# A change to a kernel

A Trainium2 kernel in Tile for eight cores. Each change is traced through the code before it is run; then its result is given, and at the end why.

## The inputs

From the reference program:

~~~python
D_MODEL = 1024
BATCH = 1
SEQ = 512
DEPTH = 1
HEAD_DIM = 64
D_MIX = D_MODEL
SWA_WIDTH = D_MIX // 2
MOBA_WIDTH = D_MIX - SWA_WIDTH
SWA_Q_HEADS = SWA_WIDTH // HEAD_DIM
SWA_KV_HEADS = 2
SWA_KV_WIDTH = SWA_KV_HEADS * HEAD_DIM
MOBA_HEADS = MOBA_WIDTH // HEAD_DIM
N_HEADS_TOTAL = SWA_Q_HEADS + MOBA_HEADS
WINDOW = 128
SWA_BLOCK = 128
MOBA_BLOCK = 256
MOBA_TOPK = 3
MOBA_QCHUNK = 32
NUM_BUCKETS = 32
MAX_DISTANCE = 1024
PLE_DIM = 256
RMS_EPS = 1e-6
IN_SPLITS = (SWA_WIDTH, SWA_KV_WIDTH, SWA_KV_WIDTH, SWA_WIDTH,
             MOBA_WIDTH, MOBA_WIDTH, MOBA_WIDTH, MOBA_WIDTH)
IN_COLS = sum(IN_SPLITS)
kernel_name = "hybrid_swa_sink_moba_t5bias_ple"
_drawn_inputs = setup_float32
def setup_float32(seed: int = 0) -> dict:
    key = jax.random.key(0)
    ks = jax.random.split(key, 12)
    f32 = jnp.float32
    return {
        "x": jax.random.normal(ks[0], (BATCH, SEQ, D_MODEL), f32),
        "p": jax.random.normal(ks[1], (DEPTH, BATCH, SEQ, PLE_DIM), f32),
        "norm_in": 1.0 + 0.02 * jax.random.normal(ks[2], (DEPTH, D_MODEL), f32),
        "w_in": jax.random.normal(ks[3], (DEPTH, D_MODEL, IN_COLS), f32) * D_MODEL ** -0.5,
        "sinks": 0.5 * jax.random.normal(ks[4], (DEPTH, SWA_Q_HEADS), f32),
        "rel_bias": 0.5 * jax.random.normal(ks[5], (NUM_BUCKETS, N_HEADS_TOTAL), f32),
        "w_out": jax.random.normal(ks[6], (DEPTH, D_MIX, D_MODEL), f32) * D_MIX ** -0.5,
        "ple_norm": 1.0 + 0.02 * jax.random.normal(ks[7], (DEPTH, D_MODEL), f32),
        "w_ple_gate": jax.random.normal(ks[8], (DEPTH, D_MODEL, D_MODEL), f32) * D_MODEL ** -0.5,
        "w_ple_proj": jax.random.normal(ks[9], (DEPTH, PLE_DIM, D_MODEL), f32) * (0.5 * PLE_DIM ** -0.5),
        "final_norm": 1.0 + 0.02 * jax.random.normal(ks[10], (D_MODEL,), f32),
    }
def setup_float32(seed=0):
    import zlib
    import numpy as np
    out = dict(_drawn_inputs(seed))
    spreads = {}
    factors = {'norm_in': 8.0,
     'sinks': 54.619,
     'ple_norm': 64.0,
     'final_norm': 8.539,
     'p': 7.411,
     'w_ple_gate': 8.0,
     'w_ple_proj': 7.444}
    for name, (base, spread) in spreads.items():
        noise = np.random.default_rng([zlib.crc32(name.encode()), seed]).standard_normal(out[name].shape)
        drawn = base * np.exp(spread * noise) if base else spread * noise
        out[name] = __import__('jax').numpy.asarray(drawn.astype(out[name].dtype))
    for name, factor in factors.items():
        out[name] = (out[name] * factor).astype(out[name].dtype)
    return out
def setup_inputs():
    return {k: jnp.asarray(v).astype(jnp.bfloat16) for k, v in setup_float32(0).items()}
~~~

## The kernel

This version passes the check below.

~~~python
import math
import numpy as np
import ml_dtypes
import concourse.bass as bass
import concourse.tile as tile
from concourse import mybir
from concourse.kernels.custom_comms.operand import get_peer_info
from concourse.libnrt import PhysicalAddress, logical_to_physical_core_id
F32 = mybir.dt.float32
BF = mybir.dt.bfloat16
F16 = mybir.dt.float16
F32R = mybir.dt.float32r
ALU = mybir.AluOpType
ACTF = mybir.ActivationFunctionType
AX = mybir.AxisListType
GROUPS = [list(range(8))]
NEG = -1.0e30
EPS = 1e-6
MS = 1.0 / 64.0
def input_shard_spec():
    return {}
def _bucket(d):
    n = max(int(d), 0)
    if n < 16:
        return n
    v = np.float32(np.log(np.float32(n) / np.float32(16))) / np.float32(math.log(1024 / 16)) * np.float32(16)
    return min(16 + int(v), 31)
def _onehots():
    oh = np.zeros((33, 1024), np.float32)
    for y in range(640):
        d = 511 - y
        if d >= 0:
            oh[_bucket(d), y] = 1.0
        else:
            oh[32, y] = NEG
    for y in range(384):
        d = 255 - y
        if 0 <= d < 128:
            oh[_bucket(d), 640 + y] = 1.0
        else:
            oh[32, 640 + y] = NEG
    return oh.astype(ml_dtypes.bfloat16)
def _consts():
    c = np.zeros((128, 256), np.float32)
    c[:, 0:128] = np.eye(128)
    c[:, 128:256] = np.eye(128)[::-1]
    return c.astype(ml_dtypes.bfloat16)
def kernel(tc, ins, outs):
    nc = tc.nc
    x = ins["x"][0]
    p = ins["p"][0][0]
    w_in = ins["w_in"][0]
    w_out = ins["w_out"][0]
    w_gate = ins["w_ple_gate"][0]
    w_proj = ins["w_ple_proj"][0]
    out = outs[0][0]
    oh_d = nc.inline_tensor(_onehots(), "bias_onehot")
    cst_d = nc.inline_tensor(_consts(), "const_mats")
    rv_d = nc.dram_tensor("rv_scratch", [1024], BF)
    engs = {mybir.EngineType.PE, mybir.EngineType.Activation, mybir.EngineType.DVE,
            mybir.EngineType.Pool, mybir.EngineType.SP}
    with (
        tc.sbuf_pool(name="sb", bufs=1) as sb,
        tc.sbuf_pool(name="att", bufs=2) as att,
        tc.psum_pool(name="ps", bufs=1) as ps,
        tc.manual_schedule(engines=engs),
    ):
        def bank(i, shape, dt, name):
            return ps.tile(shape, dt, name=name, tag="b%d" % i)
        def warm(b_, n_, w=512):
            w_ = bank(b_, [128, 512], F32, "wrm")
            for _ in range(n_):
                nc.tensor.matmul(w_[:, 0:w], zt[:, 0:128], zt[:, 0:w], start=True, stop=True)
        def hold(dma, after):
            tc.add_manual_dep(dma.ins, after.ins.name, mybir.DependencyInfo(mybir.DependencyClass.Sync, mybir.DependencyReason.DATA), reason="keep the DMA engines free for the exchange")
        tab = sb.tile([33, 16], BF, name="tab")
        nc.vector.memset(tab[:], 1.0)
        zt = sb.tile([128, 512], BF, name="zt")
        nc.vector.memset(zt[:], 0.0)
        tl = sb.tile([128, 1], F32, name="tl")
        nc.scalar.activation(tl[:], zt[:, 0:1], ACTF.Exp)
        nc.scalar.dma_start(out=tab[0:32, :], in_=ins["rel_bias"][:, :])
        oh = sb.tile([33, 1024], BF, name="oh")
        nc.scalar.dma_start(out=oh[:], in_=oh_d[:, :])
        gg = sb.tile([16, 128], BF, name="gg")
        nc.gpsimd.dma_start(out=gg[0:8, :], in_=ins["norm_in"][0].rearrange("(k p) -> k p", p=128))
        nc.gpsimd.dma_start(out=gg[8:16, :], in_=ins["ple_norm"][0].rearrange("(k p) -> k p", p=128))
        cst = sb.tile([128, 256], BF, name="cst")
        nc.sync.dma_start(out=cst[:], in_=cst_d[:, :])
        xs = sb.tile([128, 4, 1024], BF, name="xs")
        for t in range(4):
            nc.sync.dma_start(out=xs[:, t, :], in_=x[t * 128:(t + 1) * 128, :])
        pid = nc.sync.partition_id()
        warm(7, 6)
        ident = cst[:, 0:128]
        anti = cst[:, 128:256]
        pidg = nc.gpsimd.partition_id()
        tc2 = sb.tile([33, 2], BF, name="tc2")
        nc.gpsimd.tensor_copy(out=tc2[:].rearrange("p (s o) -> p s o", o=1),
                              in_=tab[:].rearrange("p (s h) -> p s h", s=2)[:, :, bass.ds(pidg, 1)])
        id32 = sb.tile([128, 128], F32, name="id32")
        nc.gpsimd.tensor_copy(out=id32[:], in_=ident)
        id16 = sb.tile([128, 128], F16, name="id16")
        nc.gpsimd.tensor_copy(out=id16[:], in_=ident)
        mhalf = sb.tile([128, 4], F32, name="mhalf")
        nc.gpsimd.memset(mhalf[:], -0.5)
        sel = sb.tile([4, 4, 128], F32R, name="sel")
        nc.gpsimd.tensor_copy(out=sel[:], in_=ident[0:4, 0:4].unsqueeze(2).broadcast_to([4, 4, 128]))
        idm = sb.tile([32, 32], BF, name="idm")
        nc.gpsimd.tensor_scalar(out=idm[:], in0=cst[0:32, 0:32], scalar1=MS, scalar2=None, op0=ALU.mult)
        sink = sb.tile([128, 8], BF, name="sink")
        nc.gpsimd.dma_start(out=sink[:], in_=ins["sinks"][0:1, :].broadcast_to([128, 8]))
        W = sb.tile([128, 8, 8, 64], BF, name="W")
        SEG = [(0, 1), (1280, 1), (512, 4), (1792, 1), (768, 1), (2816, 1), (640, 4), (2304, 1)]
        def load_w(s):
            o, dv = SEG[s]
            h = pid if dv == 1 else pid // 4
            nc.sync.dma_start(
                out=W[:, :, s, :],
                in_=w_in[:, o:o + 512 // dv].rearrange("(k p) c -> p k c", p=128)[:, :, bass.ds(h * 64, 64)],
            )
        TB = sb.tile([128, 512], BF, name="TB")
        TS = sb.tile([128, 257], BF, name="TS")
        rvc = sb.tile([128, 8], F32, name="rvc")
        rv = sb.tile([8, 128], BF, name="rv")
        wo = sb.tile([128, 8, 1024], BF, name="wo")
        wg = sb.tile([128, 8, 1024], BF, name="wg")
        wp = sb.tile([128, 2, 1024], BF, name="wp")
        xm = sb.tile([32, 2, 1024], BF, name="xm")
        pm = sb.tile([32, 2, 256], BF, name="pm")
        fn = sb.tile([128, 256], BF, name="fn")
        xg = sb.tile([128, 8, 512], F16, name="xg")
        ss = sb.tile([128, 5], F32, name="ss")
        sqj = sb.tile([128, 1024], BF, name="sqj")
        sqj2 = sb.tile([128, 1024], BF, name="sqj2")
        rm = sb.tile([128, 4], F32, name="rm")
        r1 = sb.tile([128, 4], F32, name="r1")
        rh = sb.tile([128, 4], F32, name="rh")
        rT = sb.tile([4, 128], F32R, name="rT")
        rbc = sb.tile([128, 512], F32, name="rbc")
        gf = sb.tile([128, 16], F32, name="gf")
        xt = [bank(k, [128, 2, 512], BF, "xt%d" % k) for k in range(4)]
        def xpose(t, ks=range(8)):
            for k in ks:
                nc.tensor.transpose(xt[k // 2][:, k % 2, t * 128:(t + 1) * 128], xs[:, t, k * 128:(k + 1) * 128], ident)
        def sq_act(t, c0, c1, o):
            nc.scalar.activation(sqj[:, c0:c1], xs[:, t, c0:c1], ACTF.Square, accum_out=ss[:, o:o + 1])
        def sq_dve(t, c0, c1, o):
            nc.vector.scalar_tensor_tensor(
                out=sqj2[:, c0:c1], in0=xs[:, t, c0:c1], scalar=1.0, in1=xs[:, t, c0:c1],
                op0=ALU.mult, op1=ALU.mult, accum_out=ss[:, o:o + 1])
        xpose(0)
        sq_act(0, 0, 1024, 0)
        sq_dve(1, 0, 1024, 1)
        xpose(1)
        rvp = bank(6, [128, 8], F32, "rvp")
        for j in range(8):
            h = 1 if j < 5 else 0
            nc.tensor.matmul(rvp[:, j:j + 1], oh[:, j * 128:(j + 1) * 128], tc2[:, h:h + 1], start=(j == 0), stop=True, skip_group_check=True)
        gps = bank(4, [128, 16], BF, "gps")
        nc.tensor.transpose(gps[:], gg[:], ident[0:16, 0:16])
        nc.vector.tensor_copy(out=rvc[:], in_=rvp[:])
        nc.vector.tensor_copy(out=gf[:], in_=gps[:])
        xpose(2, range(0, 5))
        rvt = bank(5, [8, 128], F32, "rvt")
        nc.tensor.transpose(rvt[:], rvc[:], id32[:])
        nc.vector.tensor_copy(out=rv[:], in_=rvt[:])
        xpose(2, range(5, 8))
        sq_act(2, 0, 1024, 2)
        xpose(3)
        sq_dve(3, 0, 512, 3)
        sq_act(3, 512, 1024, 4)
        warm(7, 3)
        for s in range(3):
            load_w(s)
        nc.sync.dma_start(out=rv_d[:].rearrange("(a b) -> a b", a=8), in_=rv[:])
        for s in range(3, 5):
            load_w(s)
        rva = rv_d[:]
        nc.sync.dma_start(out=TB[:], in_=bass.AP(rva.tensor, 0, [[1, 128], [1, 512]]))
        nc.sync.dma_start(out=TS[:, 0:256], in_=bass.AP(rva.tensor, 640, [[1, 128], [1, 256]]))
        for s in range(5, 8):
            load_w(s)
        for k in range(0, 8, 4):
            for h in range(2):
                nc.sync.dma_start(
                    out=wo[h * 64:(h + 1) * 64, k:k + 4],
                    in_=w_out[h * 512 + k * 64:h * 512 + (k + 4) * 64, :].rearrange("(s p) n -> p s n", p=64),
                )
        nc.sync.dma_start(out=xm[:], in_=x.rearrange("(c n) f -> n c f", c=2)[bass.ds(pid * 32, 32)])
        nc.sync.dma_start(out=pm[:], in_=p.rearrange("(c n) f -> n c f", c=2)[bass.ds(pid * 32, 32)])
        for q in range(4):
            nc.sync.dma_start(
                out=fn[q * 32:(q + 1) * 32, :],
                in_=ins["final_norm"][q * 256:(q + 1) * 256].unsqueeze(0).broadcast_to([32, 256]),
            )
        gates = []
        for k in range(8):
            gates.append(nc.sync.dma_start(out=wg[:, k, :], in_=w_gate[k * 128:(k + 1) * 128, :]))
        for k in range(2):
            nc.sync.dma_start(out=wp[:, k, :], in_=w_proj[k * 128:(k + 1) * 128, :])
        KO = [0, 2, 1, 3, 4, 6, 5, 7]
        for n_, k in enumerate(KO):
            src = xt[k // 2][:, k % 2, :]
            if k in (0, 1, 6):
                nc.scalar.activation(xg[:, k, :], src, ACTF.Copy, scale=gf[:, k:k + 1])
            else:
                nc.vector.tensor_scalar(out=xg[:, k, :], in0=src, scalar1=gf[:, k:k + 1], scalar2=None, op0=ALU.mult)
            if n_ == 1:
                nc.vector.tensor_tensor(out=ss[:, 3:4], in0=ss[:, 3:4], in1=ss[:, 4:5], op=ALU.add)
                nc.vector.tensor_scalar(out=rm[:], in0=ss[:, 0:4], scalar1=1.0 / 1024, scalar2=EPS, op0=ALU.mult, op1=ALU.add)
                nc.gpsimd.tensor_tensor(out=r1[:], in0=rm[:], in1=mhalf[:], op=ALU.pow)
                nc.gpsimd.tensor_copy(out=TS[:, 256:257], in_=sink[:, bass.ds(pidg, 1)])
        qT = sb.tile([128, 512], F16, name="qT")
        kT = sb.tile([128, 512], F16, name="kT")
        qps = bank(4, [128, 512], F32, "qps")
        kps = [bank(5, [128, 256], F32, "kps0"), bank(7, [128, 256], F32, "kps1")]
        for k in KO:
            nc.tensor.matmul(qps[:], W[:, k, 0:2, :].rearrange("p a b -> p (a b)"), xg[:, k, :], start=(k == KO[0]), stop=(k == KO[-1]))
            if k == KO[-2]:
                rtp = bank(6, [4, 128], F32, "rtp")
                nc.tensor.transpose(rtp[:], r1[:], id32[:])
                nc.vector.tensor_copy(out=rT[:], in_=rtp[:])
        rbp = bank(0, [128, 512], F32, "rbp")
        for t in range(4):
            nc.tensor.matmul(rbp[:, t * 128:(t + 1) * 128], sel[:, t, :], rT[:], start=True, stop=True)
        nc.scalar.copy(rbc[:], rbp[:])
        for c in range(2):
            for k in KO:
                nc.tensor.matmul(kps[c][:], W[:, k, 2:4, :].rearrange("p a b -> p (a b)"), xg[:, k, c * 256:(c + 1) * 256], start=(k == KO[0]), stop=(k == KO[-1]))
        nc.vector.tensor_scalar(out=rh[:], in0=r1[:], scalar1=0.5 * MS, scalar2=None, op0=ALU.mult)
        f1 = sb.tile([128, 32], F32, name="f1")
        fold = sb.tile([128, 4, 32], F32, name="fold")
        nc.vector.tensor_reduce(f1[:], ident.rearrange("p (b m) -> p m b", m=32), axis=AX.X, op=ALU.add)
        nc.gpsimd.tensor_copy(out=fold[:], in_=f1[:].unsqueeze(1).broadcast_to([128, 4, 32]))
        def evac_q(c):
            cs = slice(c * 256, (c + 1) * 256)
            nc.vector.scalar_tensor_tensor(out=qT[:, cs], in0=qps[:, cs], scalar=0.125, in1=rbc[:, cs], op0=ALU.mult, op1=ALU.mult)
        def evac_k(c):
            cs = slice(c * 256, (c + 1) * 256)
            nc.vector.tensor_tensor(out=kT[:, cs], in0=kps[c][:], in1=rbc[:, cs], op=ALU.mult)
        v = sb.tile([128, 4, 128], F16, name="v")
        g = sb.tile([128, 4, 128], F32, name="g")
        th = sb.tile([128, 4, 128], F32, name="th")
        sg = sb.tile([128, 4, 128], F32, name="sg")
        vgp = {}
        def proj(c, s, tl_=(0, 1)):
            if 0 in tl_:
                vgp[c, s] = bank(s // 2 - 2, [128, 2, 128], F32, "vg%d%d" % (c, s))
            for t in tl_:
                for k in range(8):
                    nc.tensor.matmul(
                        vgp[c, s][:, t, :], xg[:, k, (2 * c + t) * 128:(2 * c + t + 1) * 128],
                        W[:, k, s:s + 2, :].rearrange("p a b -> p (a b)"),
                        start=(k == 0 and t == 0), stop=(k == 7), skip_group_check=True,
                    )
        def half(c):
            return slice(2 * c, 2 * c + 2)
        def v_evac(c):
            nc.vector.tensor_tensor(out=v[:, half(c)], in0=vgp[c, 6][:], in1=rh[:, half(c)].unsqueeze(2).broadcast_to([128, 2, 128]), op=ALU.mult)
        def g_evac(c):
            nc.vector.tensor_tensor(out=g[:, half(c)], in0=vgp[c, 4][:], in1=r1[:, half(c)].unsqueeze(2).broadcast_to([128, 2, 128]), op=ALU.mult)
        def g_tanh(c):
            nc.scalar.activation(th[:, half(c)], g[:, half(c)], ACTF.Tanh, scale=0.5)
        def g_silu(c):
            nc.vector.scalar_tensor_tensor(out=sg[:, half(c)], in0=th[:, half(c)], scalar=1.0, in1=g[:, half(c)], op0=ALU.add, op1=ALU.mult)
        mixT = [sb.tile([128, 256], F16, name="mixT%d" % c) for c in range(2)]
        st = {}
        def lo_(i):
            return 0 if i else 128
        def scores(i):
            n = 128 * (i + 1)
            lo = lo_(i)
            Sa = bank(2 + 2 * (i % 2), [128, 257], F32, "Sa%d" % i)
            Sb = bank(3 + 2 * (i % 2), [128, 512], F32, "Sb%d" % i)
            nc.tensor.matmul(Sa[:, lo:257], anti, TS[:, lo:257], start=True, stop=False)
            nc.tensor.matmul(Sa[:, lo:256], qT[0:64, i * 128:(i + 1) * 128], kT[0:64, 128 * (i - 1) + lo:128 * (i + 1)], start=False, stop=True)
            nc.tensor.matmul(Sb[:, 0:n], anti, TB[:, 512 - n:512], start=True, stop=False)
            nc.tensor.matmul(Sb[:, 0:n], qT[64:128, i * 128:(i + 1) * 128], kT[64:128, 0:n], start=False, stop=True)
            st[i] = dict(Sa=Sa, Sb=Sb)
            st[i]["nm"] = att.tile([128, 2], F32, name="nm")
            st[i]["sums"] = att.tile([128, 2], F32, name="sums")
        def max_a(i):
            nc.vector.tensor_reduce(st[i]["nm"][:, 0:1], st[i]["Sa"][:, lo_(i):257], axis=AX.X, op=ALU.max, negate=True)
        def max_b(i):
            nc.vector.tensor_reduce(st[i]["nm"][:, 1:2], st[i]["Sb"][:, 0:128 * (i + 1)], axis=AX.X, op=ALU.max, negate=True)
        def exp_a(i):
            d, lo = st[i], lo_(i)
            d["Pa"] = att.tile([128, 257], F16, name="Pa")
            nc.scalar.activation(d["Pa"][:, lo:257], d["Sa"][:, lo:257], ACTF.Exp, bias=d["nm"][:, 0:1], accum_out=d["sums"][:, 0:1])
        def exp_b(i):
            d, n = st[i], 128 * (i + 1)
            d["Pb"] = att.tile([128, 512], F16, name="Pb")
            nc.scalar.activation(d["Pb"][:, 0:n], d["Sb"][:, 0:n], ACTF.Exp, bias=d["nm"][:, 1:2], accum_out=d["sums"][:, 1:2])
        def ptrans(i):
            d = st[i]
            j0 = 0 if i else 1
            PT = bank(6 + i % 2, [128, 6, 128], F16, "PT%d" % i)
            for j in range(j0, 2):
                nc.tensor.transpose(PT[:, j, :], d["Pa"][:, j * 128:(j + 1) * 128], id16[:])
            for j in range(i + 1):
                nc.tensor.transpose(PT[:, 2 + j, :], d["Pb"][:, j * 128:(j + 1) * 128], id16[:])
            d["PT"] = PT
        def pt_copy(i, act=False):
            d = st[i]
            j0, PT = (0 if i else 1), d["PT"]
            d["PTs"] = att.tile([128, 6, 128], F16, name="PTs")
            if act:
                nc.scalar.copy(d["PTs"][:, j0:3 + i, :], PT[:, j0:3 + i, :])
            else:
                nc.vector.tensor_copy(out=d["PTs"][:, j0:3 + i, :], in_=PT[:, j0:3 + i, :])
        def recip(i):
            d = st[i]
            d["rs"] = att.tile([128, 2], F32, name="rs")
            nc.vector.reciprocal(out=d["rs"][:], in_=d["sums"][:])
        def scale_gate(i):
            c = i // 2
            if i % 2 == 0:
                st["sgr", c] = att.tile([128, 4, 64], F32, name="sgr")
            h = 2 * (i % 2)
            nc.gpsimd.tensor_tensor(
                out=st["sgr", c][:, h:h + 2, :], in0=sg[:, i, :].rearrange("p (s d) -> p s d", s=2),
                in1=st[i]["rs"][:].unsqueeze(2).broadcast_to([128, 2, 64]), op=ALU.mult)
        def pv(i):
            d, c = st[i], i // 2
            PTs = d["PTs"]
            j0 = 0 if i else 1
            if i % 2 == 0:
                st["O", c] = bank(6, [128, 4, 64], F32, "O%d" % c)
            O = st["O", c]
            h = 2 * (i % 2)
            for j in range(j0, 2):
                nc.tensor.matmul(O[:, h, :], PTs[:, j, :], v[:, i - 1 + j, 0:64], start=(j == j0), stop=(j == 1), skip_group_check=True)
            for j in range(i + 1):
                nc.tensor.matmul(O[:, h + 1, :], PTs[:, 2 + j, :], v[:, j, 64:128], start=(j == 0), stop=(j == i), skip_group_check=True)
        def mix_(c):
            st["mix", c] = att.tile([128, 256], F16, name="mix")
            nc.vector.tensor_tensor(out=st["mix", c][:].rearrange("p (s d) -> p s d", s=4), in0=st["O", c][:], in1=st["sgr", c][:], op=ALU.mult)
        def mtrans(c):
            mT = bank(7, [128, 256], F16, "mT%d" % c)
            for i in range(2):
                nc.tensor.transpose(mT[:, i * 128:(i + 1) * 128], st["mix", c][:, i * 128:(i + 1) * 128], id16[:])
            st["last", c] = nc.vector.tensor_copy(out=mixT[c][:], in_=mT[:])
        mA = [sb.tile([128, 8, 32], F16, name="mA%d" % c) for c in range(2)]
        ev = [sb.tile([128, 8, 256], BF, name="ev%d" % c) for c in range(2)]
        yb = [sb.tile([128, 256], BF, name="yb%d" % c) for c in range(2)]
        pmT = sb.tile([128, 2, 2, 32], BF, name="pmT")
        s2 = {}
        def ple_t():
            pT2 = bank(2, [128, 2, 2, 32], BF, "pT2")
            for c in range(2):
                for k in range(2):
                    nc.tensor.transpose(pT2[:, c, k, :], pm[:, c, k * 128:(k + 1) * 128], ident[0:32, 0:32])
            nc.vector.tensor_copy(out=pmT[:], in_=pT2[:])
        def ple_mm(k):
            if k == 0:
                s2["pp"] = bank(2, [128, 2, 256], F32, "pp")
            for c in range(2):
                for q in range(4):
                    nc.tensor.matmul(s2["pp"][q * 32:(q + 1) * 32, c, :], pmT[:, c, k, :], wp[:, k, q * 256:(q + 1) * 256],
                                     start=(k == 0 and c == 0), stop=(k == 1), skip_group_check=True)
        def out_mm(c):
            px = bank(4 + c, [128, 256], F32, "px%d" % c)
            for q in range(4):
                nc.tensor.matmul(px[q * 32:(q + 1) * 32, :], idm[:], xm[:, c, q * 256:(q + 1) * 256], start=True, stop=False)
            for s in range(8):
                for q in range(4):
                    nc.tensor.matmul(px[q * 32:(q + 1) * 32, :], mA[c][:, s, :], wo[:, s, q * 256:(q + 1) * 256], start=False, stop=(s == 7))
            s2[c] = dict(px=px)
        def out_ev(c):
            px = s2[c]["px"]
            x1h = att.tile([128, 256], F16, name="x1h")
            nc.vector.tensor_copy(out=x1h[:], in_=px[:])
            sq2 = att.tile([128, 2], F32, name="sq2")
            junk = att.tile([128, 256], BF, name="junk")
            nc.scalar.activation(junk[:], x1h[:], ACTF.Square, accum_out=sq2[:, 0:1])
            s2[c].update(sq2=sq2, junk=junk, x1h=x1h)
        def norm(c):
            d = s2[c]
            x1p = bank(3, [128, 2, 128], F16, "x1p%d" % c)
            for j in range(2):
                nc.tensor.transpose(x1p[:, j, :], d["x1h"][:, j * 128:(j + 1) * 128], id16[:])
            d["x1T"] = att.tile([128, 2, 4, 32], F16, name="x1T")
            g2v = gf[:, 8:16].rearrange("p (q j) -> p j q", j=2).unsqueeze(3).broadcast_to([128, 2, 4, 32])
            nc.vector.tensor_tensor(out=d["x1T"][:], in0=x1p[:].rearrange("p j (q r) -> p j q r", q=4), in1=g2v, op=ALU.mult)
            fp = bank(c, [128, 1], F32, "fpa%d" % c)
            nc.tensor.matmul(fp[:], fold[:].rearrange("p a b -> p (a b)"), d["sq2"][:, 0:1], start=True, stop=True)
            rm2 = att.tile([128, 1], F32, name="rm2")
            nc.vector.tensor_scalar(out=rm2[:], in0=fp[:], scalar1=4.0 / 1024, scalar2=EPS / 1024, op0=ALU.mult, op1=ALU.add)
            d["r2"] = att.tile([128, 1], F32, name="r2")
            nc.gpsimd.tensor_tensor(out=d["r2"][:], in0=rm2[:], in1=mhalf[:, 0:1], op=ALU.pow)
        def gate(c, ks):
            d = s2[c]
            if ks[0] == 0:
                d["pg"] = bank(6 + c, [128, 256], F32, "pg%d" % c)
            for k in ks:
                for q in range(4):
                    nc.tensor.matmul(d["pg"][q * 32:(q + 1) * 32, :], d["x1T"][:, k % 2, k // 2, :], wg[:, k, q * 256:(q + 1) * 256], start=(k == 0), stop=(k == 7))
        def gate_tanh(c):
            d = s2[c]
            d["tg"] = att.tile([128, 256], F32, name="tg")
            nc.scalar.activation(d["tg"][:], d["pg"][:], ACTF.Tanh, scale=d["r2"][:])
        def fin_u(c):
            d = s2[c]
            d["u"] = att.tile([128, 256], F32, name="u")
            nc.vector.scalar_tensor_tensor(out=d["u"][:], in0=d["tg"][:], scalar=1.0, in1=s2["pp"][:, c, :], op0=ALU.add, op1=ALU.mult)
        def fin_y(c):
            d = s2[c]
            d["y"] = att.tile([128, 256], F32, name="y")
            nc.vector.scalar_tensor_tensor(out=d["y"][:], in0=d["u"][:], scalar=0.5 * MS, in1=d["px"][:], op0=ALU.mult, op1=ALU.add)
            nc.scalar.activation(d["junk"][:], d["y"][:], ACTF.Square, accum_out=d["sq2"][:, 1:2])
        def fin_r(c):
            d = s2[c]
            fq = bank(c, [128, 1], F32, "fpb%d" % c)
            nc.tensor.matmul(fq[:], fold[:].rearrange("p a b -> p (a b)"), d["sq2"][:, 1:2], start=True, stop=True)
            rm3 = att.tile([128, 1], F32, name="rm3")
            nc.vector.tensor_scalar(out=rm3[:], in0=fq[:], scalar1=4.0 / 4096, scalar2=EPS / 4096, op0=ALU.mult, op1=ALU.add)
            d["r3"] = att.tile([128, 1], F32, name="r3")
            nc.gpsimd.tensor_tensor(out=d["r3"][:], in0=rm3[:], in1=mhalf[:, 0:1], op=ALU.pow)
        def fin_o(c):
            d = s2[c]
            nc.vector.scalar_tensor_tensor(out=yb[c][:], in0=d["y"][:], scalar=d["r3"][:], in1=fn[:], op0=ALU.mult, op1=ALU.mult)
        def place(arm, r):
            lg = arm.logical - arm.logical % 8 + r
            return PhysicalAddress.from_phys(logical_to_physical_core_id(lg, arm.node_id_4), node_id=arm.node_id_4)
        def link(arm, r):
            return get_peer_info(place(arm, r), place(arm, 0))
        def to_root(arm, cc, c):
            r = arm.logical % 8
            to = link(arm, r)
            cc.remote_dma(ev[c][:, r, :], yb[c][:], remote_sem=cc.sems[2 + c], pid=to.peer_pid,
                          routing_id=to.peer_routing_id, dma_engine_mask=to.peer_dma_mask)
        ov = out.rearrange("(c r p) f -> c p r f", c=2, p=32)
        evac_q(0)
        evac_q(1)
        evac_k(0)
        scores(0)
        max_a(0)
        max_b(0)
        exp_a(0)
        exp_b(0)
        scores(1)
        max_a(1)
        max_b(1)
        exp_a(1)
        exp_b(1)
        evac_k(1)
        proj(0, 4)
        g_evac(0)
        g_tanh(0)
        proj(0, 6, (0,))
        ptrans(0)
        pt_copy(0)
        g_silu(0)
        recip(0)
        scale_gate(0)
        proj(0, 6, (1,))
        ptrans(1)
        pt_copy(1, act=True)
        recip(1)
        scale_gate(1)
        v_evac(0)
        scores(2)
        max_a(2)
        exp_a(2)
        pv(0)
        pv(1)
        mix_(0)
        max_b(2)
        exp_b(2)
        scores(3)
        max_a(3)
        exp_a(3)
        max_b(3)
        proj(1, 4)
        mtrans(0)
        hold(gates[2], st["last", 0])
        with tc.collective(replica_groups=GROUPS, shared_outs=[t[:] for t in mA + ev], sems=4) as cc:
            cc.remote_dma_broadcast_einops(mA[0][:], mixT[0][:], remote_sem=cc.sems[0], rearrange="R p (S t) -> S p R t")
            g_evac(1)
            proj(1, 6, (0,))
            ptrans(2)
            pt_copy(2)
            recip(2)
            exp_b(3)
            recip(3)
            g_tanh(1)
            g_silu(1)
            scale_gate(2)
            scale_gate(3)
            proj(1, 6, (1,))
            ptrans(3)
            v_evac(1)
            pt_copy(3)
            cc.wait_inc(cc.sems[0], 16, acquire=[mA[0][:]])
            out_mm(0)
            pv(2)
            pv(3)
            mix_(1)
            ple_t()
            mtrans(1)
            hold(gates[6], st["last", 1])
            cc.remote_dma_broadcast_einops(mA[1][:], mixT[1][:], remote_sem=cc.sems[1], rearrange="R p (S t) -> S p R t")
            out_ev(0)
            warm(0, 3)
            norm(0)
            warm(1, 3)
            cc.wait_inc(cc.sems[1], 16, acquire=[mA[1][:]])
            out_mm(1)
            out_ev(1)
            gate(0, range(8))
            gate_tanh(0)
            norm(1)
            ple_mm(0)
            gate(1, range(8))
            gate_tanh(1)
            ple_mm(1)
            fin_u(0)
            fin_y(0)
            fin_r(0)
            fin_u(1)
            fin_y(1)
            fin_o(0)
            for arm in tc.SwitchCoreId([mybir.EngineType.Pool], n=256):
                to_root(arm, cc, 0)
            fin_r(1)
            fin_o(1)
            for arm in tc.SwitchCoreId([mybir.EngineType.Pool, mybir.EngineType.SP, mybir.EngineType.Activation], n=256):
                to_root(arm, cc, 1)
                if arm.logical % 8 == 0:
                    for c in range(2):
                        cc.wait_inc(cc.sems[2 + c], sum(bin(link(arm, r).peer_dma_mask).count("1") for r in range(8)), acquire=[ev[c][:]])
                        for q in range(4):
                            eng = nc.sync if q % 2 == 0 else nc.scalar
                            eng.dma_start(out=ov[c][:, :, q * 256:(q + 1) * 256], in_=ev[c][q * 32:(q + 1) * 32])
~~~

## The check

Each version is built for the chip and then run in the instruction-level simulator with its race detector on. The run must end, and the outputs must be finite and agree with the reference within bounds. A version can fail by a data race, a semaphore race, a deadlock, NaN or inf, wrong values, a read of memory that it has not written, or a refusal by the build. The simulator fills memory that was never written with NaN and refuses most reads of bytes that still belong to an earlier tile. Tile gives a tile its slot at its first write; tiles of one tag take their slots in the order in which the code first writes them, while other ready work may be reordered; a deadlock over slots is found when the kernel is built.

## Change 1, to the kernel above

~~~diff
--- before.py
+++ after.py
@@ -81,15 +81,15 @@
         nc.scalar.activation(tl[:], zt[:, 0:1], ACTF.Exp)
         nc.scalar.dma_start(out=tab[0:32, :], in_=ins["rel_bias"][:, :])
         oh = sb.tile([33, 1024], BF, name="oh")
-        nc.scalar.dma_start(out=oh[:], in_=oh_d[:, :])
         gg = sb.tile([16, 128], BF, name="gg")
         nc.gpsimd.dma_start(out=gg[0:8, :], in_=ins["norm_in"][0].rearrange("(k p) -> k p", p=128))
         nc.gpsimd.dma_start(out=gg[8:16, :], in_=ins["ple_norm"][0].rearrange("(k p) -> k p", p=128))
         cst = sb.tile([128, 256], BF, name="cst")
-        nc.sync.dma_start(out=cst[:], in_=cst_d[:, :])
         xs = sb.tile([128, 4, 1024], BF, name="xs")
         for t in range(4):
             nc.sync.dma_start(out=xs[:, t, :], in_=x[t * 128:(t + 1) * 128, :])
+            if t == 0:
+                nc.sync.dma_start(out=cst[:], in_=cst_d[:, :])
         pid = nc.sync.partition_id()
         warm(7, 6)
         ident = cst[:, 0:128]
@@ -151,26 +151,39 @@
                 op0=ALU.mult, op1=ALU.mult, accum_out=ss[:, o:o + 1])
         xpose(0)
         sq_act(0, 0, 1024, 0)
+        nc.scalar.dma_start(out=oh[:], in_=oh_d[:, :])
         sq_dve(1, 0, 1024, 1)
         xpose(1)
+        gps = bank(4, [128, 16], BF, "gps")
+        nc.tensor.transpose(gps[:], gg[:], ident[0:16, 0:16])
+        nc.vector.tensor_copy(out=gf[:], in_=gps[:])
+        xpose(2)
+        sq_act(2, 0, 1024, 2)
+        xpose(3)
+        sq_dve(3, 0, 512, 3)
+        sq_act(3, 512, 1024, 4)
         rvp = bank(6, [128, 8], F32, "rvp")
         for j in range(8):
             h = 1 if j < 5 else 0
             nc.tensor.matmul(rvp[:, j:j + 1], oh[:, j * 128:(j + 1) * 128], tc2[:, h:h + 1], start=(j == 0), stop=True, skip_group_check=True)
-        gps = bank(4, [128, 16], BF, "gps")
-        nc.tensor.transpose(gps[:], gg[:], ident[0:16, 0:16])
         nc.vector.tensor_copy(out=rvc[:], in_=rvp[:])
-        nc.vector.tensor_copy(out=gf[:], in_=gps[:])
-        xpose(2, range(0, 5))
+        warm(7, 2)
         rvt = bank(5, [8, 128], F32, "rvt")
         nc.tensor.transpose(rvt[:], rvc[:], id32[:])
-        nc.vector.tensor_copy(out=rv[:], in_=rvt[:])
-        xpose(2, range(5, 8))
-        sq_act(2, 0, 1024, 2)
-        xpose(3)
-        sq_dve(3, 0, 512, 3)
-        sq_act(3, 512, 1024, 4)
-        warm(7, 3)
+        KO = [0, 2, 1, 3, 4, 6, 5, 7]
+        for n_, k in enumerate(KO):
+            src = xt[k // 2][:, k % 2, :]
+            if k in (0, 1, 6):
+                nc.scalar.activation(xg[:, k, :], src, ACTF.Copy, scale=gf[:, k:k + 1])
+            else:
+                nc.vector.tensor_scalar(out=xg[:, k, :], in0=src, scalar1=gf[:, k:k + 1], scalar2=None, op0=ALU.mult)
+            if n_ == 3:
+                nc.vector.tensor_copy(out=rv[:], in_=rvt[:])
+            if n_ == 1:
+                nc.vector.tensor_tensor(out=ss[:, 3:4], in0=ss[:, 3:4], in1=ss[:, 4:5], op=ALU.add)
+                nc.vector.tensor_scalar(out=rm[:], in0=ss[:, 0:4], scalar1=1.0 / 1024, scalar2=EPS, op0=ALU.mult, op1=ALU.add)
+                nc.gpsimd.tensor_tensor(out=r1[:], in0=rm[:], in1=mhalf[:], op=ALU.pow)
+                nc.gpsimd.tensor_copy(out=TS[:, 256:257], in_=sink[:, bass.ds(pidg, 1)])
         for s in range(3):
             load_w(s)
         nc.sync.dma_start(out=rv_d[:].rearrange("(a b) -> a b", a=8), in_=rv[:])
@@ -187,30 +200,11 @@
                     out=wo[h * 64:(h + 1) * 64, k:k + 4],
                     in_=w_out[h * 512 + k * 64:h * 512 + (k + 4) * 64, :].rearrange("(s p) n -> p s n", p=64),
                 )
-        nc.sync.dma_start(out=xm[:], in_=x.rearrange("(c n) f -> n c f", c=2)[bass.ds(pid * 32, 32)])
-        nc.sync.dma_start(out=pm[:], in_=p.rearrange("(c n) f -> n c f", c=2)[bass.ds(pid * 32, 32)])
-        for q in range(4):
-            nc.sync.dma_start(
-                out=fn[q * 32:(q + 1) * 32, :],
-                in_=ins["final_norm"][q * 256:(q + 1) * 256].unsqueeze(0).broadcast_to([32, 256]),
-            )
         gates = []
         for k in range(8):
             gates.append(nc.sync.dma_start(out=wg[:, k, :], in_=w_gate[k * 128:(k + 1) * 128, :]))
         for k in range(2):
             nc.sync.dma_start(out=wp[:, k, :], in_=w_proj[k * 128:(k + 1) * 128, :])
-        KO = [0, 2, 1, 3, 4, 6, 5, 7]
-        for n_, k in enumerate(KO):
-            src = xt[k // 2][:, k % 2, :]
-            if k in (0, 1, 6):
-                nc.scalar.activation(xg[:, k, :], src, ACTF.Copy, scale=gf[:, k:k + 1])
-            else:
-                nc.vector.tensor_scalar(out=xg[:, k, :], in0=src, scalar1=gf[:, k:k + 1], scalar2=None, op0=ALU.mult)
-            if n_ == 1:
-                nc.vector.tensor_tensor(out=ss[:, 3:4], in0=ss[:, 3:4], in1=ss[:, 4:5], op=ALU.add)
-                nc.vector.tensor_scalar(out=rm[:], in0=ss[:, 0:4], scalar1=1.0 / 1024, scalar2=EPS, op0=ALU.mult, op1=ALU.add)
-                nc.gpsimd.tensor_tensor(out=r1[:], in0=rm[:], in1=mhalf[:], op=ALU.pow)
-                nc.gpsimd.tensor_copy(out=TS[:, 256:257], in_=sink[:, bass.ds(pidg, 1)])
         qT = sb.tile([128, 512], F16, name="qT")
         kT = sb.tile([128, 512], F16, name="kT")
         qps = bank(4, [128, 512], F32, "qps")
@@ -220,18 +214,26 @@
             if k == KO[-2]:
                 rtp = bank(6, [4, 128], F32, "rtp")
                 nc.tensor.transpose(rtp[:], r1[:], id32[:])
-                nc.vector.tensor_copy(out=rT[:], in_=rtp[:])
+        nc.vector.tensor_copy(out=rT[:], in_=rtp[:])
         rbp = bank(0, [128, 512], F32, "rbp")
-        for t in range(4):
-            nc.tensor.matmul(rbp[:, t * 128:(t + 1) * 128], sel[:, t, :], rT[:], start=True, stop=True)
-        nc.scalar.copy(rbc[:], rbp[:])
         for c in range(2):
             for k in KO:
                 nc.tensor.matmul(kps[c][:], W[:, k, 2:4, :].rearrange("p a b -> p (a b)"), xg[:, k, c * 256:(c + 1) * 256], start=(k == KO[0]), stop=(k == KO[-1]))
+                if c == 0 and k == KO[3]:
+                    for t in range(4):
+                        nc.tensor.matmul(rbp[:, t * 128:(t + 1) * 128], sel[:, t, :], rT[:], start=True, stop=True)
+        nc.scalar.copy(rbc[:], rbp[:])
         nc.vector.tensor_scalar(out=rh[:], in0=r1[:], scalar1=0.5 * MS, scalar2=None, op0=ALU.mult)
         f1 = sb.tile([128, 32], F32, name="f1")
         fold = sb.tile([128, 4, 32], F32, name="fold")
         nc.vector.tensor_reduce(f1[:], ident.rearrange("p (b m) -> p m b", m=32), axis=AX.X, op=ALU.add)
+        nc.gpsimd.dma_start(out=xm[:], in_=x.rearrange("(c n) f -> n c f", c=2)[bass.ds(pidg * 32, 32)])
+        nc.gpsimd.dma_start(out=pm[:], in_=p.rearrange("(c n) f -> n c f", c=2)[bass.ds(pidg * 32, 32)])
+        for q in range(4):
+            nc.gpsimd.dma_start(
+                out=fn[q * 32:(q + 1) * 32, :],
+                in_=ins["final_norm"][q * 256:(q + 1) * 256].unsqueeze(0).broadcast_to([32, 256]),
+            )
         nc.gpsimd.tensor_copy(out=fold[:], in_=f1[:].unsqueeze(1).broadcast_to([128, 4, 32]))
         def evac_q(c):
             cs = slice(c * 256, (c + 1) * 256)
@@ -305,7 +307,10 @@
             d = st[i]
             j0, PT = (0 if i else 1), d["PT"]
             d["PTs"] = att.tile([128, 6, 128], F16, name="PTs")
-            if act:
+            if act == "split":
+                nc.scalar.copy(d["PTs"][:, 0:3, :], PT[:, 0:3, :])
+                nc.vector.tensor_copy(out=d["PTs"][:, 3:3 + i, :], in_=PT[:, 3:3 + i, :])
+            elif act:
                 nc.scalar.copy(d["PTs"][:, j0:3 + i, :], PT[:, j0:3 + i, :])
             else:
                 nc.vector.tensor_copy(out=d["PTs"][:, j0:3 + i, :], in_=PT[:, j0:3 + i, :])
@@ -473,52 +478,53 @@
         exp_a(3)
         max_b(3)
         proj(1, 4)
+        g_evac(1)
         mtrans(0)
-        hold(gates[2], st["last", 0])
         with tc.collective(replica_groups=GROUPS, shared_outs=[t[:] for t in mA + ev], sems=4) as cc:
             cc.remote_dma_broadcast_einops(mA[0][:], mixT[0][:], remote_sem=cc.sems[0], rearrange="R p (S t) -> S p R t")
-            g_evac(1)
             proj(1, 6, (0,))
             ptrans(2)
-            pt_copy(2)
             recip(2)
             exp_b(3)
-            recip(3)
             g_tanh(1)
             g_silu(1)
+            pt_copy(2)
+            recip(3)
             scale_gate(2)
             scale_gate(3)
             proj(1, 6, (1,))
             ptrans(3)
             v_evac(1)
-            pt_copy(3)
-            cc.wait_inc(cc.sems[0], 16, acquire=[mA[0][:]])
-            out_mm(0)
+            pt_copy(3, act="split")
             pv(2)
             pv(3)
             mix_(1)
             ple_t()
             mtrans(1)
-            hold(gates[6], st["last", 1])
+            hold(gates[7], st["last", 1])
             cc.remote_dma_broadcast_einops(mA[1][:], mixT[1][:], remote_sem=cc.sems[1], rearrange="R p (S t) -> S p R t")
+            cc.wait_inc(cc.sems[0], 16, acquire=[mA[0][:]])
+            out_mm(0)
             out_ev(0)
-            warm(0, 3)
+            warm(0, 2)
             norm(0)
-            warm(1, 3)
+            warm(1, 2)
             cc.wait_inc(cc.sems[1], 16, acquire=[mA[1][:]])
             out_mm(1)
             out_ev(1)
-            gate(0, range(8))
+            gate(0, range(4))
+            norm(1)
+            gate(0, range(4, 8))
             gate_tanh(0)
-            norm(1)
+            gate(1, range(4))
             ple_mm(0)
-            gate(1, range(8))
+            ple_mm(1)
+            gate(1, range(4, 8))
             gate_tanh(1)
-            ple_mm(1)
             fin_u(0)
             fin_y(0)
+            fin_u(1)
             fin_r(0)
-            fin_u(1)
             fin_y(1)
             fin_o(0)
             for arm in tc.SwitchCoreId([mybir.EngineType.Pool], n=256):
~~~

### Trace

1. The hunks, in order.
 - The `oh` DMA leaves its early place on the scalar queue. The `cst` DMA moves behind the first `xs` slice on sync.
 - `oh` is issued after `sq_act(0…)`. `gps` (b4) and the `gf` copy move ahead, and `xpose(2)` is whole. `rvp` (b6) and `rvt` (b5) follow `xpose(3)`, with `warm(7, 2)` between them. The `xg` loop moves ahead of the sync loads, and the `rv` copy sits in it at `n_ == 3`.
 - `xm`, `pm` and `fn` leave sync and go to gpsimd, `xm` and `pm` indexed by `pidg`.
 - The `rT` copy follows the `qps` loop. The `rbp` (b0) matmuls go inside the c=0 `kps` loop, and the `rbc` copy after it.
 - `pt_copy` gains "split".
 - In the tail, `g_evac(1)` comes before `mtrans(0)`, `hold(gates[2])` is gone, and `gates[6]` becomes `gates[7]`. The wait on `cc.sems[0]` and `out_mm(0)` follow the second broadcast. `norm(1)` sits between halves of `gate(0)`, both `ple_mm` between halves of `gate(1)`, and `fin_u(1)` before `fin_r(0)`.

2. Who writes `cst` and `oh` before they are read? `xpose(0)` reads `ident` and `xs[:, 0]`, and both DMAs are traced before it. `oh` is written by `nc.scalar.dma_start(out=oh[:]…)`, traced before the `rvp` matmuls. The ACT queue issues it after `sq_act(0)`, which needs only `xs`. Tile derives these waits, so nothing is read unwritten.

3. Early order by engine.
 - PE: xpose 0, 1, `gps`, xpose 2, 3, eight `rvp` matmuls, two warms, `rvt`.
 - DVE: sq 1, `gf`, sq 3, `rvc`, then `xg` for 2, 3, the `ss` add, and so on.
 - `rvt` needs `rvc`, which needs `rvp`; `rvp` needs `oh` and `tc2`. No step of this chain waits on a later one.
 - In the loop, n_=0 is k=0 on ACT with `gf`, already written. n_=1 is k=2 on DVE, followed by the add of `ss[:, 3:4]` and `ss[:, 4:5]`, whose writers are traced above. n_=3 copies `rvt`. n_=7 is k=7.
 - `rv` is therefore written before the `rv_d` DMA in trace order, and sync waits there. The `W` loads for s=3..7 queue behind that wait, but the `rv` chain uses no `W`.

4. `TS[:, 256:257]` is now written by Pool ahead of the DMA into `TS[:, 0:256]`. Is that an overlap? The column occupies bytes 512–513 and the DMA 0–511 of each row, so they are disjoint. `scores` reads both after both writers.

5. Banks up to the projections.
 - b5: `rvt`, `kps0`, Sb1. The `rv` copy reads `rvt` before `kps0` is first written, and DVE reaches it without `kps`.
 - b6: `rvp`, `rtp`, PT0.
 - b7: the warms, `kps1`, PT1.
 - b0: `xt0`, `rbp`. `rbp` needs `xg` 0 and 1 done, and PE has consumed those already in `qps`.
 - `rbp` runs after the fourth `kps[0]` matmul (KO[3] = 3). Could its `start=True` damage the open group? The Trainium skill's PSUM page says the clear covers only the output's bank and quadrants. `rbp` is in b0, `kps0` in b5, so the sum survives. Its four writes are single matmuls in disjoint columns.
 - `rT` on DVE is traced before them and depends on `rtp`, which PE issued inside `qps`.

6. Pool DMAs. `pidg` is Pool's own value and is already used there as an index; bounds are 7·32+32 = 256 rows. The transfers are plain copies with no cast, and the SBUF sides `xm`, `pm`, `fn[q*32…]` keep partitions in dim 0. Descriptors number about 64, 64 and 4×32, which is small. First readers are `ple_t`, `out_mm(0)` and `fin_o`, all later. `fold` follows on Pool and waits for `f1`, a DVE reduce of `ident`; DVE does not wait for `fold`.

7. The "split" copy for i=3. ACT writes PTs 0:3, DVE writes 3:6. `ptrans(3)` fills PT slots 0, 1 and 2..5, all six. PT3 is 1536 bytes, one bank, b7. The PSUM page counts an ACT read beside a DVE read of one bank as a collision. Does anything order them? Both are accesses to one tensor in one bank by two engines, which Tile's bank tracking serializes. `xt[3]` with k=6 on ACT and k=7 on DVE is the same pair. The destinations are disjoint, and `pv(3)` waits on both.

8. The held gate. `hold(gates[7], st["last", 1])` puts sync behind the `mixT[1]` copy, and both `wp` DMAs behind that. Does anything before that copy need them? `wp` is read only by `ple_mm` and `wg` only by `gate`, both traced after `mtrans(1)`. `pm`, needed by `ple_t` before `mtrans(1)`, is now on Pool. No cycle. Dropping the other hold removes only a delay; each `wg` slice still has its own DMA dependency.

9. Collective order. PE: proj(1,6) first half, ptrans 2, second half, ptrans 3, pv 2, pv 3, `ple_t`, `mtrans(1)`, `out_mm(0)`.
 - `ptrans(3)` needs `exp_b(3)`, which needs `max_b(3)`, traced before the block. `pv(2)` needs `pt_copy(2)`, behind `g_silu(1)`, behind `g_tanh(1)`, behind `exp_b(3)`. `g_evac(1)` follows `proj(1, 4)`. All point backwards.
 - b6: PT2, O1 (after `pt_copy(2)`), `pg0` (after `mix_(1)`). b7: mT0, PT3, mT1, `pg1`. b4: Sa3, `px0`. b2: Sa2, `pT2`, `pp`. b3: Sb2, x1p0, x1p1. Every predecessor's last reader is traced before the next first write.

10. Semaphores. Broadcast 0 raises `cc.sems[0]` and broadcast 1 `cc.sems[1]`, each awaited once at 16, with separate `mA` and `mixT`. Sending broadcast 1 before the first wait adds no increment that the first wait could meet. Each core sends both without waiting for the first to arrive, so cores do not wait in a ring. `out_mm(0)` still follows the acquire of `mA[0]`.

11. The gate halves. `range(4)` creates `pg`; `range(4, 8)` has `ks[0] == 4` and reuses it, with `start` only at k=0 and `stop` at k=7. Between them, `norm(1)` writes b3 and b1, and `ple_mm` writes b2, so no clear reaches b6 or b7. `ple_mm(0)` then `ple_mm(1)` keeps k order. b1: vg16, warm, fpa1, fpb1; b0 likewise.

12. The finish. ACT runs tanh 0, tanh 1, square y0, square y1. DVE runs u0, y0, u1, rm3(0), y1, o0. `u1` needs tanh 1, already ahead on ACT; rm3(0) needs square y0, which needs y0. `u`, `y` and `tg` have two slots each. No loop.

13. No fault is met. The riskiest new access is the two-engine read of PT3, closed by Tile's same-bank ordering within one tensor. Next is the held `gates[7]`, closed by `wp` having no reader before `mtrans(1)`. A pass is the forecast; what remains uncertain is how the collective treats two outstanding broadcasts.

Verdict before the run: it passes the check (chance of passing: 86 in 100).

### Result

The version passed the check.

## Why change 1 passed

A near version read memory that it had not written, or went out of bounds:

~~~text
concourse.bass_interp.WorkerFailure: Worker process crashed during simulation: 1 (exit code 1), 2 (exit code 1), 3 (exit code 1), 4 (exit code 1), 5 (exit code 1), 6 (exit code 1), 7 (exit code 1), 8 (exit code 1)
Worker 1 raised RuntimeError: Attempt to read data for sbuf tensor rv_152 (id: 24) accessed memory that's uninitialized
(The other workers' errors are in this exception's `raised`, and on stderr.)
~~~

From that version to this one:

~~~diff
--- before.py
+++ after.py
@@ -171,4 +171,18 @@
         rvt = bank(5, [8, 128], F32, "rvt")
         nc.tensor.transpose(rvt[:], rvc[:], id32[:])
+        KO = [0, 2, 1, 3, 4, 6, 5, 7]
+        for n_, k in enumerate(KO):
+            src = xt[k // 2][:, k % 2, :]
+            if k in (0, 1, 6):
+                nc.scalar.activation(xg[:, k, :], src, ACTF.Copy, scale=gf[:, k:k + 1])
+            else:
+                nc.vector.tensor_scalar(out=xg[:, k, :], in0=src, scalar1=gf[:, k:k + 1], scalar2=None, op0=ALU.mult)
+            if n_ == 3:
+                nc.vector.tensor_copy(out=rv[:], in_=rvt[:])
+            if n_ == 1:
+                nc.vector.tensor_tensor(out=ss[:, 3:4], in0=ss[:, 3:4], in1=ss[:, 4:5], op=ALU.add)
+                nc.vector.tensor_scalar(out=rm[:], in0=ss[:, 0:4], scalar1=1.0 / 1024, scalar2=EPS, op0=ALU.mult, op1=ALU.add)
+                nc.gpsimd.tensor_tensor(out=r1[:], in0=rm[:], in1=mhalf[:], op=ALU.pow)
+                nc.gpsimd.tensor_copy(out=TS[:, 256:257], in_=sink[:, bass.ds(pidg, 1)])
         for s in range(3):
             load_w(s)
@@ -192,18 +206,4 @@
         for k in range(2):
             nc.sync.dma_start(out=wp[:, k, :], in_=w_proj[k * 128:(k + 1) * 128, :])
-        KO = [0, 2, 1, 3, 4, 6, 5, 7]
-        for n_, k in enumerate(KO):
-            src = xt[k // 2][:, k % 2, :]
-            if k in (0, 1, 6):
-                nc.scalar.activation(xg[:, k, :], src, ACTF.Copy, scale=gf[:, k:k + 1])
-            else:
-                nc.vector.tensor_scalar(out=xg[:, k, :], in0=src, scalar1=gf[:, k:k + 1], scalar2=None, op0=ALU.mult)
-            if n_ == 3:
-                nc.vector.tensor_copy(out=rv[:], in_=rvt[:])
-            if n_ == 1:
-                nc.vector.tensor_tensor(out=ss[:, 3:4], in0=ss[:, 3:4], in1=ss[:, 4:5], op=ALU.add)
-                nc.vector.tensor_scalar(out=rm[:], in0=ss[:, 0:4], scalar1=1.0 / 1024, scalar2=EPS, op0=ALU.mult, op1=ALU.add)
-                nc.gpsimd.tensor_tensor(out=r1[:], in0=rm[:], in1=mhalf[:], op=ALU.pow)
-                nc.gpsimd.tensor_copy(out=TS[:, 256:257], in_=sink[:, bass.ds(pidg, 1)])
         qT = sb.tile([128, 512], F16, name="qT")
         kT = sb.tile([128, 512], F16, name="kT")
~~~

The change could most easily have broken at `rv`, whose only writer moved. In the base kernel `nc.vector.tensor_copy(out=rv[:], in_=rvt[:])` stood right after the `rvt` transpose. The change puts it inside the `xg` loop under `if n_ == 3:`. The DMA `out=rv_d[:].rearrange("(a b) -> a b", a=8), in_=rv[:]` reads `rv` after `load_w` 0 to 2.

The version holds because the whole loop is also lifted above those loads, so the copy is written before the DMA and Tile records a read after a write. The language rule is that dependencies come from the order in which the code accesses a tile.

The near version had the copy in the same `n_ == 3` place, but its loop still stood after the `w_proj` loads, below the DMA. There the DMA had no earlier writer to wait for. Its message says so: `sbuf tensor rv_152` "accessed memory that's uninitialized". The two versions differ only in the loop's place.

The `TB` and `TS` loads from `rv_d` follow that DMA in both versions. The lifted loop also needs `gf`, `ss` and `mhalf`, all written above it.

The trace in hindsight. The forecast was right. Step 3 decided it: "`rv` is therefore written before the `rv_d` DMA in trace order", which is the order the near version lacked. Step 13 ranked PT3 and `gates[7]` as riskiest and left `rv` out, though its order was already closed.

Step 6's "Descriptors number about 64, 64 and 4×32" holds: `xm[:]` and `pm[:]` are 32 partitions by 2 rows, 64 runs each, and the four `fn` DMAs are 32 rows each, 128 in all.

Recounted: 257 columns, 6·128·2 = 1536 bytes, 7·32+32 = 256. Step 3 is false in one place: its DVE list puts the `ss` add after `xg` 2 and 3, but the code writes the add and `rm` under `n_ == 1`, after `xg` 2 and before `xg` 3, as the same step says further down. The verdict does not turn on it.

The pass settles the doubt in step 13 about two outstanding broadcasts in the simulator; the chip was not run.

To carry over. When a tile's only writer is moved into a later loop, check that the loop stands above the tile's first reader in the code, because Tile orders a read only after writes already traced.
